# A change to a kernel

A Trainium2 kernel in raw Bass. Each change is traced through the code before it is run; then its result is given, and at the end why.

## The inputs

From the reference program:

~~~python
D_MODEL = 1024
BATCH = 1
SEQ = 256
DEPTH = 2
POOL_WIDTH = D_MODEL // 2
N_POOL_GROUPS = 4
POOL_GROUP_DIM = POOL_WIDTH // N_POOL_GROUPS
POOL_WINDOWS = (2, 4, 8, 16)
HGRN_WIDTH = D_MODEL // 2
HGRN_EXPAND = 128
HGRN_HEADS = HGRN_WIDTH // HGRN_EXPAND
HGRN_HK = HGRN_HEADS * HGRN_EXPAND
HGRN_HEAD_V = HGRN_WIDTH // HGRN_HEADS
CHUNK = 64
N_BRANCHES = 2
OFF_Q = POOL_WIDTH
OFF_F = OFF_Q + HGRN_HK
OFF_I = OFF_F + HGRN_HK
OFF_G = OFF_I + HGRN_WIDTH
OFF_GATES = OFF_G + HGRN_WIDTH
IN_COLS = OFF_GATES + N_BRANCHES * D_MODEL
D_FF_DENSE = 2816
N_EXPERTS = 8
TOP_K = 2
D_FF_EXPERT = 3584
N_DENSE = (DEPTH + 1) // 2
N_MOE = DEPTH // 2
EPS = 1e-6
LB_FLOOR = 1e-30
kernel_name = "hybrid_pool_hgrn2_gated_moe_trunk"
_drawn_inputs = setup_inputs
def setup_inputs(seed: int = 0) -> dict:
    key = jax.random.key(seed)
    ks = jax.random.split(key, 24)
    f32 = jnp.float32
    def w(k, shape, fan_in):
        return jax.random.normal(k, shape, f32) * (fan_in ** -0.5)
    def gain(k, shape):
        return 1.0 + 0.05 * jax.random.normal(k, shape, f32)
    return {
        "x": jax.random.normal(ks[0], (BATCH, SEQ, D_MODEL), f32),
        "attn_norm_w": gain(ks[1], (DEPTH, D_MODEL)),
        "w_in": w(ks[2], (DEPTH, D_MODEL, IN_COLS), D_MODEL),
        "gate_bias": 0.01 * jax.random.normal(ks[3], (DEPTH, N_BRANCHES * D_MODEL), f32),
        "pool_w": w(ks[4], (DEPTH, N_POOL_GROUPS, POOL_GROUP_DIM, POOL_GROUP_DIM), POOL_GROUP_DIM),
        "pool_scale": gain(ks[5], (DEPTH, POOL_WIDTH)),
        "pool_up": w(ks[6], (DEPTH, POOL_WIDTH, D_MODEL), POOL_WIDTH),
        "hgrn_lower_bounds": 0.5 * jax.random.normal(ks[7], (DEPTH, HGRN_HK), f32),
        "hgrn_norm_w": gain(ks[8], (DEPTH, HGRN_HEAD_V)),
        "hgrn_up": w(ks[9], (DEPTH, HGRN_WIDTH, D_MODEL), HGRN_WIDTH),
        "w_out": w(ks[10], (DEPTH, D_MODEL, D_MODEL), D_MODEL),
        "ffn_norm_w": gain(ks[11], (DEPTH, D_MODEL)),
        "dense_w_gate": w(ks[12], (N_DENSE, D_MODEL, D_FF_DENSE), D_MODEL),
        "dense_w_up": w(ks[13], (N_DENSE, D_MODEL, D_FF_DENSE), D_MODEL),
        "dense_w_down": w(ks[14], (N_DENSE, D_FF_DENSE, D_MODEL), D_FF_DENSE),
        "moe_router": w(ks[15], (N_MOE, D_MODEL, N_EXPERTS), D_MODEL),
        "moe_w_gate": w(ks[16], (N_MOE, N_EXPERTS, D_MODEL, D_FF_EXPERT), D_MODEL),
        "moe_w_up": w(ks[17], (N_MOE, N_EXPERTS, D_MODEL, D_FF_EXPERT), D_MODEL),
        "moe_w_down": w(ks[18], (N_MOE, N_EXPERTS, D_FF_EXPERT, D_MODEL), D_FF_EXPERT),
        "final_norm_w": gain(ks[19], (D_MODEL,)),
    }
def setup_inputs(seed=0):
    import zlib
    import numpy as np
    out = dict(_drawn_inputs(seed))
    spreads = {}
    factors = {'gate_bias': 4.382}
    for name, (base, spread) in spreads.items():
        noise = np.random.default_rng([zlib.crc32(name.encode()), seed]).standard_normal(out[name].shape)
        drawn = base * np.exp(spread * noise) if base else spread * noise
        out[name] = __import__('jax').numpy.asarray(drawn.astype(out[name].dtype))
    for name, factor in factors.items():
        out[name] = (out[name] * factor).astype(out[name].dtype)
    return out
~~~

## The kernel

This version passes the check below. Parts that the changes do not touch are left out, as marked.

~~~python
from contextlib import ExitStack
import concourse.bass as bass
from concourse import mybir
F32 = mybir.dt.float32
F32R = mybir.dt.float32r
I32 = mybir.dt.int32
U32 = mybir.dt.uint32
ALU = mybir.AluOpType
ACT = mybir.ActivationFunctionType
AX_X = mybir.AxisListType.X
P = 128
T = 256
TH = T // P
D = 1024
KT = D // P
DEPTH = 2
HEADS = 4
POOL_TILES = 4
WINDOWS = (2, 4, 8, 16)
PAD = 16
F_DENSE = 2816
N_EXP = 8
# ... lines 23 to 28 left out
LN_EXP = "natural_log_exp_and_others"
UNIT = 2048
SPLITS = 3
POOL_QUARTERS = 2
POOL_QUARTERS_EXP = 1
GROUP = 512
GT = GROUP // P
CAP = 96
MAX_EXTRA = (2 * T) // (CAP + 1)
ITEMS = N_EXP + MAX_EXTRA
COLS = ITEMS + 1
LEVELS = ["diag", "cross"] + [64, 32, 16, 8, 4, 2, 1]
NL = len(LEVELS)
C_ATTN, C_FFN, C_BIAS, C_PSCALE, C_LB, C_HNORM, C_ROWS = 0, 16, 32, 64, 72, 80, 82
# ... lines 43 to 48 left out
DENSE = dense_groups(F_DENSE)
# ... lines 50 to 57 left out
def plan():
    jobs, units, ahead = {}, [], {}
    a_units = [0]
    def job(*key):
        jobs[key if len(key) > 1 else key[0]] = len(jobs)
        event(*key)
    def event(*key):
        ahead[key if len(key) > 1 else key[0]] = len(units) + SPLITS
    def chunk(name, l, c, parts, keys, last="job", value=None):
        for key in keys:
            job(*key)
        for part in range(parts):
            if part < parts - 1:
                a_units[0] += 1
                units.append((name, l, c, part, "unit", a_units[0]))
            else:
                units.append((name, l, c, part, last, keys[-1] if last == "job" else value))
        for key in keys:
            ahead[key] = len(units) - 1 + SPLITS
        if last == "down":
            ahead["down", c] = len(units) - 1 + SPLITS
    job("params")
    for i in range(4):
# ... lines 81 to 94 stand in the diff
        job("norm", l, 1)
        if l == 0:
            for kind, i in swiglu_order(DENSE):
# ... lines 98 to 105 left out
                else:
                    chunk("dense_d", l, i, full, [], "down", i + 1)
# ... lines 108 to 115 stand in the diff
          hgrn_norm_w, hgrn_up, w_out, ffn_norm_w, dense_w_gate, dense_w_up, dense_w_down,
          moe_router, moe_w_gate, moe_w_up, moe_w_down, final_norm_w, out):
    JOB, UNITS, AHEAD, A_LOOP = plan()
    U_LOOP = len(UNITS)
    UNIT_OF = {u[:4]: n for n, u in enumerate(UNITS)}
# ... lines 121 to 126 left out
    for kind, i, part in MOE:
# ... lines 128 to 144 left out
    with ExitStack() as ctx:
        def sb(name, shape, dt=F32):
            return ctx.enter_context(nc.sbuf_tensor(name, shape, dt))
        def sem(name):
            return ctx.enter_context(nc.semaphore(name))
# ... lines 150 to 152 left out
        xT = sb("xT", [P, KT, T])
# ... lines 154 to 158 left out
        gates_mem = sb("gates_mem", [P, 16 * T])
        G = sb("G", [P, HEADS, T])
        og_mem = sb("og_mem", [P, HEADS * T])
        v_tok = sb("v_tok", [P, TH, HEADS * P])
        e_mem = sb("e_mem", [P, 2, HEADS * T])
        score_mem = sb("score_mem", [P, 3 * 512])
        th_mem = sb("th_mem", [P, 4 * T])
        masks = sb("masks", [P, NL - 2, P])
        ident = sb("ident", [P, P])
# ... lines 168 to 170 left out
        before = sb("before", [P, P])
        scan_keep = sb("scan_keep", [P, T])
        rows = sb("rows", [C_ROWS, P])
        cols = sb("cols", [P, C_ROWS])
        half_bias = sb("half_bias", [P, 32])
        half_hnorm = sb("half_hnorm", [P, DEPTH])
        lb = sb("lb", [P, DEPTH, HEADS])
# ... lines 178 to 180 left out
        lb_tmp = sb("lb_tmp", [P, 4, HEADS])
        eps = sb("eps", [P, 1])
        poolw = sb("poolw", [P, POOL_TILES, P])
        rms_ln = sb("rms_ln", [P, T])
        rstd = sb("rstd", [P, T])
        inv_pos = sb("inv_pos", [P, POOL_TILES, PAD])
        pool_head = sb("pool_head", [P, POOL_TILES, PAD])
# ... lines 188 to 195 left out
        n_items = sb("n_items", [P, 1], I32)
        fin = sb("fin", [P, 6])
        n_zero = sb("n_zero", [P, 1])
        h_full = qk_mem[:, :].rearrange("p (k t) -> p k t", k=KT)
        sq = e_mem[:, :, :].rearrange("p a (k t) -> p (a k) t", t=T)
        qT = qk_mem[:, 0:HEADS * T].rearrange("p (h t) -> p h t", h=HEADS)
        kT = qk_mem[:, HEADS * T:].rearrange("p (h t) -> p h t", h=HEADS)
        gates = gates_mem[:, :].rearrange("p (k t) -> p k t", k=16)
        og = og_mem[:, :].rearrange("p (h t) -> p h t", h=HEADS)
# ... lines 205 to 215 stand in the diff
        x_tok = gates_mem[:, TH * D:].rearrange("p (a d) -> p a d", a=TH)
        def tiles_of(mem, n=KT, at=0):
            return mem[:, at:at + n * T].rearrange("p (k t) -> p k t", k=n)
        h_parts = tiles_of(a_hi), tiles_of(a_lo)
        mix_parts = tiles_of(b_hi, 4), tiles_of(b_lo, 4)
# ... lines 221 to 230 left out
        at = [0]
# ... lines 232 to 241 left out
        gap = scratch(TH)
        gap_e = scratch(TH)
        gap_1 = scratch(TH)
        w1 = scratch(TH)
        w2 = scratch(TH)
        hot1 = scratch(TH, 8).rearrange("p (a e) -> p a e", a=TH)
        hot2 = scratch(TH, 8).rearrange("p (a e) -> p a e", a=TH)
        wt1 = scratch(TH, 8).rearrange("p (a e) -> p a e", a=TH)
        wt2 = scratch(TH, 8).rearrange("p (a e) -> p a e", a=TH)
        chosen = scratch(TH, 8).rearrange("p (a e) -> p a e", a=TH)
        comb = scratch(TH, 8).rearrange("p (a e) -> p a e", a=TH)
# ... lines 253 to 270 left out
        job_bank = [ctx.enter_context(nc.psum_tensor(f"job_bank{i}", [P, 512], F32)) for i in range(4)]
        acc = [ctx.enter_context(nc.psum_tensor(f"acc{i}", [P, 512], F32)) for i in range(4)]
# ... lines 273 to 281 left out
        mix_hi_ready = sem("mix_hi_ready")
        mix_ready = sem("mix_ready")
        o_full_ready = sem("o_full_ready")
        o_hi_ready = sem("o_hi_ready")
        merged_full_ready = sem("merged_full_ready")
# ... lines 287 to 292 stand in the diff
        out_taken = sem("out_taken")
# ... lines 294 to 296 left out
        poolw_landed = sem("poolw_landed")
# ... lines 298 to 300 left out
        job_done = sem("job_done")
        job_taken = [sem(f"job_taken{i}") for i in range(4)]
        down_done = sem("down_done")
        lb_max_ready = sem("lb_max_ready")
        lb_exp_ready = sem("lb_exp_ready")
# ... lines 306 to 315 left out
        win_ready = sem("win_ready")
        pooled_ready = sem("pooled_ready")
# ... lines 318 to 329 left out
        gap_ready = sem("gap_ready")
        gap_exp_ready = sem("gap_exp_ready")
        chosen_ready = sem("chosen_ready")
        tables_ready = sem("tables_ready")
# ... lines 334 to 342 left out
        pool_step = sem("pool_step")
        dve_step = sem("dve_step")
        def done(eng, n):
            eng.wait_ge(job_done, n + 1)
        def taken(eng, n):
            eng.wait_ge(job_taken[n % 4], n // 4 + 1)
        def bank_free(eng, n):
            if n >= 4:
                taken(eng, n - 4)
# ... lines 352 to 375 left out
            def feed(limit):
                while fed[0] < min(limit, U_LOOP):
                    split_one(fed[0])
                    fed[0] += 1
# ... lines 380 to 382 left out
            def feed(limit):
                while fed[0] < limit:
                    c = fed[0]
                    if c < ITEM_UNITS:
                        split_item(c, it)
                    else:
                        with eng.If(n_reg > it + 1):
                            split_item(c - ITEM_UNITS, it + 1)
                    fed[0] += 1
# ... lines 392 to 397 left out
        def kf(mem, s, width=GROUP):
# ... lines 399 to 468 left out
        def _(pool):
            steps = [0]
            def step(ins):
                steps[0] += 1
                ins.then_inc(pool_step, 1)
            def settle():
                pool.wait_ge(pool_step, steps[0])
# ... lines 476 to 515 left out
            def lo_part(n, it=None):
                m = n if it is None else it * ITEM_UNITS + n
                q = UNIT // 4 * (4 - (POOL_QUARTERS if it is None else POOL_QUARTERS_EXP))
                s, b = n % RING, n % SPLITS
                pool.wait_ge(hi_done, m + 1)
                g.tensor_tensor(w_lo[:, b, q:], ring[:, s, q:], w_hi[:, b, q:].bitcast(F32), ALU.subtract
                                ).then_inc(lo_pool, 1)
# ... lines 523 to 543 left out
            pool.wait_ge(tables_ready, 1)
            n_reg = pool.value_load(n_items[0:1, 0:1], min_val=N_EXP, max_val=ITEMS)
            with pool.Fori(0, n_reg) as it:
# ... lines 547 to 552 stand in the diff
            def bank(n):
                return job_bank[n % 4]
            def hi_part(n, it=None, freed=None):
                if it is None:
                    landed_wait(act, n)
                    if n >= SPLITS:
                        unit_freed(act, n - SPLITS) if freed is None else freed()
                else:
                    landed_wait(act, n, it)
# ... lines 562 to 568 stand in the diff
                a, k0 = i // 2, 4 * (i % 2)
# ... lines 570 to 577 stand in the diff
                    ks = slice(2 * i, 2 * i + 2)
# ... lines 579 to 582 left out
                    elif l == 0:
                        for j in (i // 2, 2 + i // 2):
                            taken(act, JOB["x_in", j])
# ... lines 586 to 591 stand in the diff
                                     ).then_inc(job_taken[n % 4], 1)
                taken(act, n)
                nc.scalar.activation(rstd[:], rms_ln[:], ACT.Exp, scale=-0.5).then_inc(rstd_ready, 1)
                if (l, w) != (DEPTH - 1, 1):
# ... lines 596 to 601 stand in the diff
                done(act, n)
                nc.scalar.activation(th[:, n % 4, :], bank(n)[:, 0:T], ACT.Tanh, scale=0.5).then_inc(th_ready, 1)
            for l in range(DEPTH):
# ... lines 605 to 616 left out
                for a in range(TH):
# ... lines 618 to 620 left out
                    nc.scalar.activation(v_tok[:, a, :], bank(n)[:], ACT.Copy).then_inc(job_taken[n % 4], 1)
                for j in range(POOL_TILES):
                    n = JOB["u", l, j]
# ... lines 624 to 642 stand in the diff
                for c in range(4):
# ... lines 644 to 647 left out
                    for j in range(4 * c, 4 * c + 4):
                        n = JOB["gate", l, j]
                        feed(AHEAD["gate", l, j])
                        done(act, n)
# ... lines 652 to 661 stand in the diff
# ... lines 662 to 666 left out
                for i in range(2):
                    act.wait_ge(o_ln, 2 * l + i + 1)
                    nc.scalar.activation(e_mem[:, 0, i * 512:(i + 1) * 512], e_mem[:, 0, i * 512:(i + 1) * 512],
                                         ACT.Exp, scale=-0.5).then_inc(o_rstd_ready, 1)
                for i in range(2):
                    act.wait_ge(o_full_ready, 2 * l + i + 1)
# ... lines 673 to 680 stand in the diff
                norm(l, 1)
                if l == 0:
# ... lines 683 to 688 left out
                    for j in range(sum(DENSE)):
# ... lines 690 to 692 left out
                        if j >= 1:
# ... lines 694 to 721 stand in the diff
# ... lines 722 to 750 left out
        def _(dve):
            v = nc.vector
            steps = [0]
            def step(ins):
                steps[0] += 1
                ins.then_inc(dve_step, 1)
            def settle():
                dve.wait_ge(dve_step, steps[0])
            def bank(n):
                return job_bank[n % 4]
            def lo_part(n, it=None):
                m = n if it is None else it * ITEM_UNITS + n
                q = UNIT // 4 * (4 - (POOL_QUARTERS if it is None else POOL_QUARTERS_EXP))
                s, b = n % RING, n % SPLITS
                dve.wait_ge(hi_done, m + 1)
                v.tensor_tensor(w_lo[:, b, 0:q], ring[:, s, 0:q], w_hi[:, b, 0:q].bitcast(F32), ALU.subtract
                                ).then_inc(lo_dve, 1)
            def lo_of(parts, full, at):
                return v.tensor_tensor(parts[1][at], full, parts[0][at].bitcast(F32), ALU.subtract)
# ... lines 770 to 804 left out
# ... lines 805 to 811 stand in the diff
                def lo(k):
                    dve.wait_ge(h_hi_ready, at + k + 1)
                    sl = (slice(None), k, slice(None))
                    lo_of(h_parts, h_full[sl], sl).then_inc(h_ready, 1)
                for k in range(KT):
                    c = (C_FFN if w else C_ATTN) + KT * l + k
                    v.scalar_tensor_tensor(out=h_full[:, k, :], in0=xT[:, k, :], scalar=cols[:, c:c + 1], in1=rstd[:],
                                           op0=ALU.mult, op1=ALU.mult).then_inc(h_full_ready, 1)
                    if k >= 1 and not last:
# ... lines 821 to 829 stand in the diff
            for l in range(DEPTH):
                norm(l, 0)
# ... lines 832 to 838 stand in the diff
# ... lines 839 to 843 left out
                    v.scalar_tensor_tensor(out=kT[:, j, :], in0=expf[:, j, :], scalar=half_one_lb[:, l, j:j + 1],
# ... lines 845 to 856 stand in the diff
                    v.tensor_tensor_scan(G[:, j, :], scan_keep[:], sig[:, j, :], 0.0, ALU.mult, ALU.add
                                         ).then_inc(gsum_ready, 1)
                dve.wait_ge(gsum_ready, HEADS * (l + 1))
# ... lines 860 to 881 left out
                def take(lev):
# ... lines 883 to 892 left out
                    for a in range(TH):
# ... lines 894 to 898 left out
# ... lines 899 to 927 stand in the diff
# ... lines 928 to 932 left out
# ... lines 933 to 939 stand in the diff
                        feed(AHEAD[name, l, i] - (i < 2))
                        done(dve, n)
                        g = gates_mem[:, first * T + i * 512:first * T + (i + 1) * 512]
# ... lines 943 to 951 stand in the diff
                    step(v.scalar_tensor_tensor(out=o_full[:, i * 512:(i + 1) * 512], in0=acc[i][:],
# ... lines 953 to 955 left out
                for i in range(2):
                    part = o_full[:, i * 512:(i + 1) * 512]
                    v.tensor_tensor(part, part, og_mem[:, i * 512:(i + 1) * 512], ALU.mult).then_inc(o_full_ready, 1)
                for i in range(2):
                    dve.wait_ge(o_hi_ready, 2 * l + i + 1)
# ... lines 961 to 966 stand in the diff
                    lo_of(merged_parts, gates[sl], sl).then_inc(merged_ready, 1)
# ... lines 968 to 985 left out
                if l == 0:
# ... lines 987 to 1006 left out
                    for i in range(4):
# ... lines 1008 to 1013 stand in the diff
            taken(dve, n)
# ... lines 1015 to 1023 left out
            for a in range(TH):
                step(v.tensor_scalar(hot1[:, a, :], iota_e[:], top_f[:, a, 0:1], None, ALU.is_equal))
# ... lines 1026 to 1043 stand in the diff
            step(v.tensor_scalar(rank1, bank(n)[:, 0:16].rearrange("p (a e) -> p a e", a=TH), 1.0, None, ALU.add))
            v.tensor_copy(count, bank(n)[:, 16:24]).then_inc(job_taken[n % 4], 1)
# ... lines 1046 to 1053 left out
            step(v.tensor_tensor(over, over1, over2, ALU.add))
# ... lines 1055 to 1060 stand in the diff
                                        op1=ALU.subtract))
# ... lines 1062 to 1101 left out
            def tokens_lo(first):
                for i in range(2):
                    dve.wait_ge(xe_hi_ready, first + (i + 1))
# ... lines 1105 to 1112 stand in the diff
            dve.wait_ge(xe_ready, 2)
            v.memset(gap, 0.0).then_inc(pair_taken[1], 1)
# ... lines 1115 to 1162 left out
        def _(pe):
            def bank(n):
                return job_bank[n % 4]
# ... lines 1166 to 1192 left out
            def norm(l, w):
                n = JOB["norm", l, w]
                bank_free(pe, n)
                for k in range(KT):
                    if k % 2 == 0:
                        pe.wait_ge(sq_ready, KT // 2 * (2 * l + w) + k // 2 + 1)
# ... lines 1199 to 1205 stand in the diff
                    b = split(name, l, c, part)
# ... lines 1207 to 1212 stand in the diff
                            kk = part * per + k
                            if h_wait and j == 0:
# ... lines 1215 to 1219 left out
                        if part == parts - 1 and name != "dense_g":
# ... lines 1221 to 1234 stand in the diff
                            ds = slice((2 * i + h) * P, (2 * i + h + 1) * P)
                            for k in range(2):
                                kk = 2 * part + k
                                mm = three(bank(n)[:, h * T:(h + 1) * T], ((hi[:, k, ds], lo[:, k, ds]),
                                                                           (src[0][:, kk, :], src[1][:, kk, :])),
                                           kk == 0 and h == 0, kk == 3, skip_group_check=True)
                        if part == 1:
                            mm.then_inc(job_done, 1)
                    if part == 0:
                        mm.then_inc(unit_done, 1)
            def level(l, lev):
                if lev >= 2:
                    pe.wait_ge(level_taken, 2 * (NL * l + lev - 1))
                if LEVELS[lev] != "diag":
                    pe.wait_ge(scaled_ready, 2 * ((NL - 1) * l + lev))
                e = e_mem[:, lev % 2, :].rearrange("p (h t) -> p h t", h=HEADS)
                pair = acc[2 * (lev % 2)], acc[2 * (lev % 2) + 1]
                for hd in range(HEADS):
                    for a in range(1 if LEVELS[lev] == "cross" else TH):
                        ts = slice(a * P, (a + 1) * P)
                        if LEVELS[lev] == "diag":
                            s_op, t_op = kT[:, hd, ts], qT[:, hd, ts]
                        elif LEVELS[lev] == "cross":
                            s_op, t_op = e[:, hd, 0:P], e[:, hd, P:T]
                        else:
                            s_op, t_op = e[:, hd, ts], e[:, hd, ts]
                        mm = nc.tensor.matmul(pair[a][:, hd * P:(hd + 1) * P], s_op, t_op, start=True, stop=True)
                mm.then_inc(level_done, 1)
            for l in range(DEPTH):
# ... lines 1264 to 1269 left out
                for part in range(2):
                    b = split("v", l, 0, part)
                    for a in range(TH):
# ... lines 1273 to 1280 left out
                        if part == 1:
# ... lines 1282 to 1296 stand in the diff
                        for q in range(HEADS):
                            taken(pe, JOB["q", l, q])
# ... lines 1299 to 1306 stand in the diff
                for hd in range(HEADS):
# ... lines 1308 to 1311 left out
                    nc.tensor.matmul(o_b, v_tok[:, 0, hs], score_x[:, hd, :], start=True, stop=False)
# ... lines 1313 to 1322 stand in the diff
                    project("w_out", l, c, [("w_out", l, 4 * c + j) for j in range(4)], merged_parts,
                            h_wait=(lambda k: pe.wait_ge(merged_ready, 4 * l + k // 2 + 1)) if c == 0 else None)
# ... lines 1325 to 1352 left out
            for a in range(TH):
                for k in range(KT):
                    if a == 0:
                        pe.wait_ge(h_full_ready, KT * (2 * DEPTH - 1) + k + 1)
# ... lines 1357 to 1371 stand in the diff
            pe.wait_ge(chosen_ready, 1)
            b = bank(n)
            nc.tensor.matmul(b[:, 0:8], before[:], chosen[:, 0, :], start=True, stop=True)
            nc.tensor.matmul(b[:, 8:16], ones[:], chosen[:, 0, :], start=True, stop=False)
# ... lines 1376 to 1381 stand in the diff
                        mm = nc.tensor.matmul(job_bank[2 + k // 4][:, (k % 4) * CAP:(k % 4 + 1) * CAP],
# ... lines 1383 to 1387 left out
            for n in range(len(JOB) - 4, len(JOB)):
# ... lines 1389 to 1394 stand in the diff
                def split_i(kind, i, part):
# ... lines 1396 to 1476 left out
~~~

## The check

Each version is built for the chip and then run in the instruction-level simulator with its race detector on. The run must end, and the outputs must be finite and agree with the reference within bounds. A version can fail by a data race, a semaphore race, a deadlock, NaN or inf, wrong values, a read of memory that it has not written, or a refusal by the build. The simulator fills memory that was never written with NaN and refuses most reads of bytes that still belong to an earlier tile.

## Change 1, to the kernel above

~~~diff
--- before.py
+++ after.py
@@ -81,14 +81,16 @@
         job("x_in", i)
     for l in range(DEPTH):
         job("norm", l, 0)
-        for name, n in (("f", 4), ("q", 4), ("v", 2), ("u", 4), ("g", 4)):
+        for name, n in (("f", 4), ("q", 4), ("v", 2), ("u", 4)):
             chunk(name, l, 0, 2, [(name, l, j) for j in range(n)])
-        for j in range(POOL_TILES):
-            job("mix", l, j)
         for c in range(4):
             chunk("gate", l, c, 2, [("gate", l, 4 * c + j) for j in range(4)])
+            if c == 0:
+                for j in range(POOL_TILES):
+                    job("mix", l, j)
+        chunk("g", l, 0, 2, [("g", l, j) for j in range(4)])
+        event("o", l)
         chunk("pool_up", l, 0, 2, [("y_pool", l, j) for j in range(4)])
-        event("o", l)
         chunk("hgrn_up", l, 0, 2, [("y_hgrn", l, j) for j in range(4)])
         for c in range(2):
             chunk("w_out", l, c, 2, [("w_out", l, 4 * c + j) for j in range(4)])
@@ -108,8 +110,6 @@
     job("logits")
     for i in range(4):
         job("h_tok", i)
-    for i in range(4):
-        job("x_tok", i)
     job("ranks")
     return jobs, units, ahead, a_units[0]
 def build(nc, x, attn_norm_w, w_in, gate_bias, pool_w, pool_scale, pool_up, hgrn_lower_bounds,
@@ -205,11 +205,12 @@
         expf = e_mem[:, 0, :].rearrange("p (h t) -> p h t", h=HEADS)
         sig = e_mem[:, 1, :].rearrange("p (h t) -> p h t", h=HEADS)
         PW = POOL_TILES * (PAD + T)
-        pu, pb, pc = (gates_mem[:, i * PW:(i + 1) * PW].rearrange("p (g t) -> p g t", g=POOL_TILES) for i in range(3))
+        pu, pb, pc = (m.rearrange("p (g t) -> p g t", g=POOL_TILES) for m in
+                      (gates_mem[:, 16 * T - PW:], score_mem[:, 0:PW], gates_mem[:, 16 * T - 2 * PW:16 * T - PW]))
         th = th_mem[:, :].rearrange("p (b t) -> p b t", b=4)
         score = score_mem[:, 0:TH * HEADS * P].rearrange("p (a h t) -> p a h t", a=TH, h=HEADS)
         score_x = score_mem[:, 1024:1536].rearrange("p (h t) -> p h t", h=HEADS)
-        mixed = score_mem[:, 0:POOL_TILES * T].rearrange("p (g t) -> p g t", g=POOL_TILES)
+        mixed = og_mem[:, :].rearrange("p (g t) -> p g t", g=POOL_TILES)
         o_sq = th_mem
         o_full = e_mem[:, 1, :]
         h_tok = gates_mem[:, 0:TH * D].rearrange("p (a d) -> p a d", a=TH)
@@ -287,6 +288,8 @@
         merged_hi_ready = sem("merged_hi_ready")
         hid_hi_ready = sem("hid_hi_ready")
         hid_ready = sem("hid_ready")
+        x_tok_done = sem("x_tok_done")
+        x_tok_taken = sem("x_tok_taken")
         turned = sem("turned")
         xe_hi_ready = sem("xe_hi_ready")
         xe_ready = sem("xe_ready")
@@ -547,6 +550,7 @@
                 feeder_i(pool, it, n_reg, lambda c, i: lo_part(U_LOOP + c, i))(ITEM_UNITS + SPLITS)
         @block.scalar
         def _(act):
+            nc.scalar.preload_act_table_set(LN_EXP)
             act.dma_start(poolw[:], pool_w[0].rearrange("g c d -> c g d")).then_inc(poolw_landed, 16)
             act.dma_start(router[:], moe_router[0].rearrange("(k p) e -> p k e", p=P)).then_inc(router_landed, 16)
             act.wait_ge(consts, 1)
@@ -562,7 +566,6 @@
                     unit_freed_i(act, n - U_LOOP - SPLITS, it)
                 nc.scalar.activation(w_hi[:, n % SPLITS, :], ring[:, n % RING, :], ACT.Copy).then_inc(hi_done, 1)
             feed = feeder(act, hi_part)
-            feed(SPLITS)
             for i in range(4):
                 n = JOB["x_in", i]
                 done(act, n)
@@ -570,8 +573,6 @@
                 nc.scalar.activation(xT[:, k0:k0 + 4, a * P:(a + 1) * P],
                                      bank(n)[:].rearrange("p (k t) -> p k t", k=4), ACT.Copy
                                      ).then_inc(job_taken[n % 4], 1)
-            act.wait_ge(lb_max_ready, 1)
-            nc.scalar.activation(lb_tmp[:, 0:2, :], lb[:, :, :], ACT.Exp).then_inc(lb_exp_ready, 1)
             def norm(l, w):
                 nc.scalar.preload_act_table_set(LN_EXP)
                 for i in range(KT // 2):
@@ -586,6 +587,10 @@
                     else:
                         act.wait_ge(x_ready, i + 1)
                     nc.scalar.activation(sq[:, ks, :], xT[:, ks, :], ACT.Square).then_inc(sq_ready, 1)
+                if (l, w) == (0, 0):
+                    act.wait_ge(lb_max_ready, 1)
+                    nc.scalar.activation(lb_tmp[:, 0:2, :], lb[:, :, :], ACT.Exp).then_inc(lb_exp_ready, 1)
+                    feed(1)
                 n = JOB["norm", l, w]
                 done(act, n)
                 nc.scalar.activation(rms_ln[:], bank(n)[:, 0:T], ACT.Ln, bias=eps[:, 0:1]
@@ -596,6 +601,8 @@
                     for k in range(KT):
                         act.wait_ge(h_full_ready, KT * (2 * l + w) + k + 1)
                         nc.scalar.activation(h_parts[0][:, k, :], h_full[:, k, :], ACT.Copy).then_inc(h_hi_ready, 1)
+                        if (l, w, k) == (0, 0, 3):
+                            feed(2)
             def tanh_half(*key):
                 n = JOB[key]
                 feed(AHEAD[key])
@@ -624,19 +631,6 @@
                     feed(AHEAD["u", l, j])
                     done(act, n)
                     nc.scalar.activation(pu[:, j, PAD:], bank(n)[:, 0:T], ACT.Copy).then_inc(job_taken[n % 4], 1)
-                for j in range(HEADS):
-                    tanh_half("g", l, j)
-                for j in range(POOL_TILES):
-                    n = JOB["mix", l, j]
-                    c = C_PSCALE + POOL_TILES * l + j
-                    done(act, n)
-                    nc.scalar.activation(mixed[:, j, :], bank(n)[:, 0:T], ACT.Copy, scale=cols[:, c:c + 1]
-                                         ).then_inc(job_taken[n % 4], 1)
-                if l + 1 < DEPTH:
-                    act.dma_start(poolw[:], pool_w[l + 1].rearrange("g c d -> c g d")).then_inc(poolw_landed, 16)
-                for j in range(POOL_TILES):
-                    taken(act, JOB["mix", l, j])
-                    nc.scalar.activation(mix_parts[0][:, j, :], mixed[:, j, :], ACT.Copy).then_inc(mix_hi_ready, 1)
                 def level_exp(lev):
                     act.wait_ge(arg_ready, 2 * ((NL - 1) * l + lev))
                     nc.scalar.activation(e_mem[:, lev % 2, :], e_mem[:, lev % 2, :], ACT.Exp).then_inc(exp_ready, 1)
@@ -652,10 +646,26 @@
                         nc.scalar.activation(gates[:, j, :], bank(n)[:, 0:T], ACT.Tanh, scale=0.5,
                                              bias=half_bias[:, 16 * l + j:16 * l + j + 1]
                                              ).then_inc(job_taken[n % 4], 1)
-                feed(UNIT_OF["pool_up", l, 0, 0] + SPLITS)
+                    if c == 0:
+                        for j in range(POOL_TILES):
+                            n = JOB["mix", l, j]
+                            c = C_PSCALE + POOL_TILES * l + j
+                            done(act, n)
+                            nc.scalar.activation(mixed[:, j, :], bank(n)[:, 0:T], ACT.Copy, scale=cols[:, c:c + 1]
+                                                 ).then_inc(job_taken[n % 4], 1)
+                        if l + 1 < DEPTH:
+                            act.dma_start(poolw[:], pool_w[l + 1].rearrange("g c d -> c g d")).then_inc(poolw_landed, 16)
+                        for j in range(POOL_TILES):
+                            taken(act, JOB["mix", l, j])
+                            nc.scalar.activation(mix_parts[0][:, j, :], mixed[:, j, :], ACT.Copy).then_inc(mix_hi_ready, 1)
+                feed(UNIT_OF["g", l, 0, 0] + SPLITS)
                 level_exp(NL - 1)
+                for j in range(HEADS):
+                    tanh_half("g", l, j)
                 nc.scalar.preload_act_table_set(LN_EXP)
                 feed(AHEAD["o", l])
+                for j in range(HEADS):
+                    taken(act, JOB["g", l, j])
                 for i in range(2):
                     act.wait_ge(o_done, 2 * l + i + 1)
                     nc.scalar.activation(o_sq[:, i * 512:(i + 1) * 512], acc[i][:], ACT.Square
@@ -673,8 +683,10 @@
                     nc.scalar.activation(o_parts[0][:, 2 * i:2 * i + 2, :],
                                          o_full[:, i * 512:(i + 1) * 512].rearrange("p (h t) -> p h t", h=2), ACT.Copy
                                          ).then_inc(o_hi_ready, 1)
-                feed(AHEAD["y_hgrn", l, 0])
+                feed(AHEAD["y_hgrn", l, 0] - 1)
                 for i in range(4):
+                    if i == 1:
+                        feed(AHEAD["y_hgrn", l, 0])
                     act.wait_ge(merged_full_ready, 4 * l + i + 1)
                     nc.scalar.activation(merged_parts[0][:, 2 * i:2 * i + 2, :], gates[:, 2 * i:2 * i + 2, :], ACT.Copy
                                          ).then_inc(merged_hi_ready, 1)
@@ -694,28 +706,31 @@
                             hid_hi(j - 1)
                     hid_hi(sum(DENSE) - 1)
                     feed(AHEAD["down", len(DENSE) - 1])
-            for name, dst in (("h_tok", h_tok), ("x_tok", x_tok)):
-                for i in range(4):
-                    n = JOB[name, i]
-                    done(act, n)
-                    nc.scalar.activation(dst[:, i // 2, (i % 2) * 512:(i % 2) * 512 + 512], bank(n)[:], ACT.Copy
-                                         ).then_inc(job_taken[n % 4], 1)
-                if name == "h_tok":
-                    act.wait_ge(gap_ready, 1)
-                    nc.scalar.activation(gap_e, gap, ACT.Exp).then_inc(gap_exp_ready, 1)
+            for c in range(SPLITS):
+                hi_part(U_LOOP + c)
+            for i in range(4):
+                n = JOB["h_tok", i]
+                done(act, n)
+                nc.scalar.activation(h_tok[:, i // 2, (i % 2) * 512:(i % 2) * 512 + 512], bank(n)[:], ACT.Copy
+                                     ).then_inc(job_taken[n % 4], 1)
+            act.wait_ge(gap_ready, 1)
+            nc.scalar.activation(gap_e, gap, ACT.Exp).then_inc(gap_exp_ready, 1)
+            nc.scalar.preload_act_table(ACT.Tanh)
+            for i in range(4):
+                act.wait_ge(x_tok_done, i + 1)
+                nc.scalar.activation(x_tok[:, i // 2, (i % 2) * 512:(i % 2) * 512 + 512], acc[i][:], ACT.Copy
+                                     ).then_inc(x_tok_taken, 1)
             act.dma_start(qk_mem[:, 0:D], final_norm_w.rearrange("(o d) -> o d", o=1).to_broadcast([P, D])
                           ).then_inc(fnw_landed, 16)
-            act.wait_ge(tables_ready, 1)
-            n_reg = act.value_load(n_items[0:1, 0:1], min_val=N_EXP, max_val=ITEMS)
             def tokens_hi():
                 for i in range(2):
                     nc.scalar.activation(xe_parts[0][:, 4 * i:4 * i + 4, :],
                                          job_bank[2 + i][:, 0:4 * CAP].rearrange("p (k c) -> p k c", k=4), ACT.Copy
                                          ).then_inc(xe_hi_ready, 1)
-            for c in range(SPLITS):
-                hi_part(U_LOOP + c)
             act.wait_ge(pair_done, 1)
             tokens_hi()
+            act.wait_ge(tables_ready, 1)
+            n_reg = act.value_load(n_items[0:1, 0:1], min_val=N_EXP, max_val=ITEMS)
             with act.Fori(0, n_reg) as it:
                 feed_i = feeder_i(act, it, n_reg, lambda c, i: hi_part(U_LOOP + c, i))
                 def hidden_hi(i):
@@ -805,7 +820,7 @@
             v.tensor_scalar(half_one_lb[:], one_lb[:], 0.5, None, ALU.mult).then_inc(params_ready, 1)
             def norm(l, w):
                 if (l, w) == (0, 0):
-                    feed(SPLITS)
+                    feed(1)
                 dve.wait_ge(rstd_ready, 2 * l + w + 1)
                 last = (l, w) == (DEPTH - 1, 1)
                 at = KT * (2 * l + w)
@@ -821,9 +836,9 @@
                         lo(k - 1)
                 if not last:
                     lo(KT - 1)
-            def twice_silu(dst, name, l, j):
+            def twice_silu(dst, name, l, j, ahead=0):
                 n = JOB[name, l, j]
-                feed(AHEAD[name, l, j])
+                feed(AHEAD[name, l, j] - ahead)
                 dve.wait_ge(th_ready, TH_OF[name, l, j] + 1)
                 v.scalar_tensor_tensor(out=dst, in0=th[:, n % 4, :], scalar=1.0, in1=bank(n)[:, 0:T],
                                        op0=ALU.add, op1=ALU.mult).then_inc(job_taken[n % 4], 1)
@@ -832,7 +847,7 @@
                 if l == 0:
                     dve.wait_ge(params_ready, 1)
                     dve.wait_ge(consts, 2)
-                for j in range(HEADS):
+                def forget(j):
                     feed(AHEAD["f", l, j])
                     taken(dve, JOB["f", l, j])
                     step(v.tensor_scalar(expf[:, j, :], expf[:, j, :], EXP_CEIL, None, ALU.min))
@@ -845,12 +860,14 @@
                                            in1=sig[:, j, :], op0=ALU.mult, op1=ALU.mult).then_inc(key_ready, 1)
                     v.tensor_scalar(sig[:, j, :], sig[:, j, :], one_lb[:, l, j:j + 1], lb_floor[:, l, j:j + 1],
                                     ALU.mult, ALU.add).then_inc(forget_ready, 1)
-                    if j % 2:
-                        feed(AHEAD["q", l, 0] - (j == 1))
                 for k in range(KT):
                     dve.wait_ge(h_ready, KT * 2 * l + k + 1)
+                for j in range(HEADS - 1):
+                    forget(j)
+                feed(AHEAD["q", l, 0] - 1)
                 for j in range(HEADS):
-                    twice_silu(qT[:, j, :], "q", l, j)
+                    twice_silu(qT[:, j, :], "q", l, j, ahead=1)
+                forget(HEADS - 1)
                 feed(AHEAD["q", l, 3] + 1)
                 dve.wait_ge(logf_ready, l + 1)
                 for j in range(HEADS):
@@ -899,29 +916,22 @@
                         ins.then_inc(level_taken, 1)
                 arguments(1)
                 feed(AHEAD["u", l, 3])
-                dve.wait_ge(win_ready, l + 1)
-                step(v.tensor_tensor(pool_head[:, 0::2, :], pb[:, 0::2, PAD:2 * PAD], inv_pos[:, 0::2, :], ALU.mult))
-                step(v.tensor_tensor(pool_head[:, 1::2, :], pc[:, 1::2, PAD:2 * PAD], inv_pos[:, 1::2, :], ALU.mult))
-                settle()
-                v.tensor_tensor(pu[:, :, PAD:2 * PAD], pool_head[:], pu[:, :, PAD:2 * PAD], ALU.subtract
-                                ).then_inc(pooled_ready, 1)
-                for g, w in enumerate(WINDOWS):
-                    src = (pb, pc)[g % 2]
-                    v.scalar_tensor_tensor(out=pu[:, g, 2 * PAD:], in0=src[:, g, 2 * PAD:], scalar=1.0 / w,
-                                           in1=pu[:, g, 2 * PAD:], op0=ALU.mult, op1=ALU.subtract
-                                           ).then_inc(pooled_ready, 1)
-                for j in range(HEADS):
-                    twice_silu(og[:, j, :], "g", l, j)
-                for j in range(POOL_TILES):
-                    dve.wait_ge(mix_hi_ready, POOL_TILES * l + j + 1)
-                    sl = (slice(None), j, slice(None))
-                    lo_of(mix_parts, mixed[sl], sl).then_inc(mix_ready, 1)
-                dve.wait_ge(mix_ready, POOL_TILES * (l + 1))
+                def pooled():
+                    dve.wait_ge(win_ready, l + 1)
+                    step(v.tensor_tensor(pool_head[:, 0::2, :], pb[:, 0::2, PAD:2 * PAD], inv_pos[:, 0::2, :], ALU.mult))
+                    step(v.tensor_tensor(pool_head[:, 1::2, :], pc[:, 1::2, PAD:2 * PAD], inv_pos[:, 1::2, :], ALU.mult))
+                    settle()
+                    v.tensor_tensor(pu[:, :, PAD:2 * PAD], pool_head[:], pu[:, :, PAD:2 * PAD], ALU.subtract
+                                    ).then_inc(pooled_ready, 1)
+                    for g, w in enumerate(WINDOWS):
+                        src = (pb, pc)[g % 2]
+                        v.scalar_tensor_tensor(out=pu[:, g, 2 * PAD:], in0=src[:, g, 2 * PAD:], scalar=1.0 / w,
+                                               in1=pu[:, g, 2 * PAD:], op0=ALU.mult, op1=ALU.subtract
+                                               ).then_inc(pooled_ready, 1)
                 for j in range(HEADS):
                     taken(dve, JOB["q", l, j])
-                    taken(dve, JOB["g", l, j])
                 for c in range(5):
-                    first = UNIT_OF["gate", l, c, 0] if c < 4 else UNIT_OF["pool_up", l, 0, 0]
+                    first = UNIT_OF["gate", l, c, 0] if c < 4 else UNIT_OF["g", l, 0, 0]
                     if c > 0:
                         arguments(2 * c)
                         if 2 * c + 1 < NL:
@@ -933,7 +943,20 @@
                     if 2 * c + 1 < NL:
                         scale_qk(2 * c + 1)
                         feed(first + 1 + SPLITS)
+                    if c == 0:
+                        pooled()
+                    if c == 2:
+                        for j in range(POOL_TILES):
+                            dve.wait_ge(mix_hi_ready, POOL_TILES * l + j + 1)
+                            sl = (slice(None), j, slice(None))
+                            lo_of(mix_parts, mixed[sl], sl).then_inc(mix_ready, 1)
                 take(NL - 1)
+                dve.wait_ge(mix_ready, POOL_TILES * (l + 1))
+                for j in range(HEADS):
+                    twice_silu(og[:, j, :], "g", l, j)
+                for j in range(HEADS):
+                    taken(dve, JOB["g", l, j])
+                feed(AHEAD["o", l])
                 def twice_gated(name, first):
                     for i in range(4):
                         n = JOB[name, l, i]
@@ -943,9 +966,6 @@
                         v.scalar_tensor_tensor(out=g, in0=g, scalar=1.0, in1=bank(n)[:], op0=ALU.add, op1=ALU.mult
                                                ).then_inc(job_taken[n % 4], 1)
                         yield i
-                for _ in twice_gated("y_pool", 0):
-                    pass
-                feed(AHEAD["o", l])
                 for i in range(2):
                     dve.wait_ge(o_sq_ready, 2 * l + i + 1)
                     dve.wait_ge(o_rstd_ready, 2 * l + i + 1)
@@ -961,6 +981,8 @@
                     sl = (slice(None), slice(2 * i, 2 * i + 2), slice(None))
                     lo_of(o_parts, o_full[:, i * 512:(i + 1) * 512].rearrange("p (h t) -> p h t", h=2), sl
                           ).then_inc(o_ready, 1)
+                for _ in twice_gated("y_pool", 0):
+                    pass
                 def merged_lo(i):
                     dve.wait_ge(merged_hi_ready, 4 * l + i + 1)
                     sl = (slice(None), slice(2 * i, 2 * i + 2), slice(None))
@@ -1008,6 +1030,8 @@
                         v.tensor_tensor(xT[:, 2 * i:2 * i + 2, :], acc[i][:].rearrange("p (d t) -> p d t", d=2),
                                         xT[:, 2 * i:2 * i + 2, :], ALU.add).then_inc(x_ready, 1)
                     dve.wait_ge(x_ready, 4)
+            lo_part(U_LOOP)
+            lo_part(U_LOOP + 1)
             n = JOB["logits"]
             done(dve, n)
             v.tensor_copy(lg, bank(n)[:, 0:16].rearrange("p (a e) -> p a e", a=TH)).then_inc(job_taken[n % 4], 1)
@@ -1026,18 +1050,7 @@
                 step(v.tensor_scalar(hot2[:, a, :], iota_e[:], top_f[:, a, 1:2], None, ALU.is_equal))
             settle()
             v.tensor_tensor(chosen, hot1, hot2, ALU.add).then_inc(chosen_ready, 1)
-            dve.wait_ge(gap_exp_ready, 1)
-            step(v.tensor_scalar(gap_1, gap_e, 1.0, None, ALU.add))
-            settle()
-            step(v.reciprocal(w1, gap_1))
-            settle()
-            step(v.tensor_tensor(w2, w1, gap_e, ALU.mult))
-            settle()
-            for a in range(TH):
-                step(v.tensor_scalar(wt1[:, a, :], hot1[:, a, :], w1[:, a:a + 1], None, ALU.mult))
-                step(v.tensor_scalar(wt2[:, a, :], hot2[:, a, :], w2[:, a:a + 1], None, ALU.mult))
-            settle()
-            step(v.tensor_tensor(comb, wt1, wt2, ALU.add))
+            lo_part(U_LOOP + 2)
             step(v.memset(ones8, 1.0))
             n = JOB["ranks"]
             done(dve, n)
@@ -1055,6 +1068,18 @@
             settle()
             for a in range(TH):
                 v.tensor_scalar(sel[:, a, :], iota_c[:], rank1[:, a, 0:1], None, ALU.is_equal).then_inc(sel_ready, 1)
+            dve.wait_ge(gap_exp_ready, 1)
+            step(v.tensor_scalar(gap_1, gap_e, 1.0, None, ALU.add))
+            settle()
+            step(v.reciprocal(w1, gap_1))
+            settle()
+            step(v.tensor_tensor(w2, w1, gap_e, ALU.mult))
+            settle()
+            for a in range(TH):
+                step(v.tensor_scalar(wt1[:, a, :], hot1[:, a, :], w1[:, a:a + 1], None, ALU.mult))
+                step(v.tensor_scalar(wt2[:, a, :], hot2[:, a, :], w2[:, a:a + 1], None, ALU.mult))
+            settle()
+            step(v.tensor_tensor(comb, wt1, wt2, ALU.add))
             step(v.tensor_tensor_scan(cum, ones8, over, 0.0, ALU.mult, ALU.add))
             settle()
             step(v.scalar_tensor_tensor(out=start, in0=cum, scalar=float(N_EXP), in1=over, op0=ALU.add,
@@ -1105,8 +1130,6 @@
                     sl = (slice(None), slice(4 * i, 4 * i + 4), slice(None))
                     lo_of(xe_parts, job_bank[2 + i][:, 0:4 * CAP].rearrange("p (k c) -> p k c", k=4), sl
                           ).then_inc(xe_ready, 1)
-            for c in range(SPLITS):
-                lo_part(U_LOOP + c)
             v.memset(sel_wT[:, 0, :], 0.0).then_inc(pair_taken[0], 1)
             v.memset(sel_wT[:, 1, :], 0.0).then_inc(out_taken, 4)
             tokens_lo(0)
@@ -1199,7 +1222,7 @@
                     mm = nc.tensor.matmul(bank(n)[:, 0:T], mean_d[:], sq[:, k, :], start=(k == 0), stop=(k == KT - 1))
                 mm.then_inc(job_done, 1)
                 keep_warm(8)
-            def project(name, l, c, keys, src, width=GROUP, at=0, h_wait=None, free=True, kts=KT):
+            def project(name, l, c, keys, src, width=GROUP, at=0, h_wait=None, free=True, kts=KT, between={}):
                 per = UNIT // width
                 parts = kts // per
                 for part in range(parts):
@@ -1207,6 +1230,8 @@
                     hi, lo = kf(w_hi, b, width), kf(w_lo, b, width)
                     for j, key in enumerate(keys):
                         n = JOB[key]
+                        if (part, j) in between:
+                            between[part, j]()
                         if part == 0 and free:
                             bank_free(pe, n)
                         for k in range(per):
@@ -1221,14 +1246,14 @@
                             mm.then_inc(job_done, 1)
                     if part < parts - 1 or name == "dense_g":
                         mm.then_inc(unit_done, 1)
-            def project_up(name, l, key, src, between=None):
+            def project_up(name, l, key, src, between={}):
                 for part in range(2):
-                    if part == 1 and between:
-                        between()
                     b = split(name, l, 0, part)
                     hi, lo = fd(w_hi, b), fd(w_lo, b)
                     for i in range(4):
                         n = JOB[key, l, i]
+                        if (part, i) in between:
+                            between[part, i]()
                         if part == 0:
                             bank_free(pe, n)
                         for h in range(2):
@@ -1282,15 +1307,7 @@
                             mm.then_inc(job_done, 1)
                     if part == 0:
                         mm.then_inc(unit_done, 1)
-                for name in "ug":
-                    project(name, l, 0, [(name, l, j) for j in range(4)], h_parts)
-                pe.wait_ge(pooled_ready, 5 * (l + 1))
-                pe.wait_ge(poolw_landed, 16 * (l + 1))
-                for g in range(POOL_TILES):
-                    n = JOB["mix", l, g]
-                    bank_free(pe, n)
-                    nc.tensor.matmul(bank(n)[:, 0:T], poolw[:, g, :], pu[:, g, PAD:], start=True, stop=True
-                                     ).then_inc(job_done, 1)
+                project("u", l, 0, [("u", l, j) for j in range(4)], h_parts)
                 for c in range(4):
                     project("gate", l, c, [("gate", l, 4 * c + j) for j in range(4)], h_parts)
                     if c == 0:
@@ -1299,8 +1316,15 @@
                         pe.wait_ge(key_ready, HEADS * (l + 1))
                     level(l, 2 * c)
                     level(l, 2 * c + 1)
-                pe.wait_ge(mix_ready, POOL_TILES * (l + 1))
-                project_up("pool_up", l, "y_pool", mix_parts, between=lambda: level(l, NL - 1))
+                    if c == 0:
+                        pe.wait_ge(pooled_ready, 5 * (l + 1))
+                        pe.wait_ge(poolw_landed, 16 * (l + 1))
+                        for g in range(POOL_TILES):
+                            n = JOB["mix", l, g]
+                            bank_free(pe, n)
+                            nc.tensor.matmul(bank(n)[:, 0:T], poolw[:, g, :], pu[:, g, PAD:], start=True, stop=True
+                                             ).then_inc(job_done, 1)
+                project("g", l, 0, [("g", l, j) for j in range(4)], h_parts, between={(1, 0): lambda: level(l, NL - 1)})
                 pe.wait_ge(level_taken, 2 * NL * (l + 1))
                 for j in range(TH):
                     taken(pe, JOB["v", l, j])
@@ -1313,10 +1337,13 @@
                     mm = nc.tensor.matmul(o_b, v_tok[:, 1, hs], score[:, 1, hd, :], start=False, stop=True)
                     if hd % 2:
                         mm.then_inc(o_done, 1)
-                for i in range(2):
+                def o_mean(i):
                     pe.wait_ge(o_sq_ready, 2 * l + i + 1)
                     nc.tensor.matmul(acc[2 + i][:], mean_h[:], o_sq[:, i * 512:(i + 1) * 512], start=True, stop=True
                                      ).then_inc(o_mean_done, 1)
+                pe.wait_ge(mix_ready, POOL_TILES * (l + 1))
+                project_up("pool_up", l, "y_pool", mix_parts,
+                           between={(0, 2): lambda: o_mean(0), (0, 3): lambda: o_mean(1)})
                 pe.wait_ge(o_ready, 2 * (l + 1))
                 project_up("hgrn_up", l, "y_hgrn", o_parts)
                 for c in range(2):
@@ -1357,15 +1384,16 @@
                     mm = nc.tensor.matmul(bank(n)[:, a * N_EXP:(a + 1) * N_EXP], h_full[:, k, a * P:(a + 1) * P],
                                           router[:, k, :], start=(k == 0), stop=(k == KT - 1))
             mm.then_inc(job_done, 1)
-            for name, src in (("h_tok", h_full), ("x_tok", xT)):
-                for i in range(4):
-                    n = JOB[name, i]
-                    bank_free(pe, n)
-                    for k in range(4):
-                        kk = (i % 2) * 4 + k
-                        mm = nc.tensor.transpose(bank(n)[:, k * P:(k + 1) * P],
-                                                 src[:, kk, (i // 2) * P:(i // 2 + 1) * P], ident[:])
-                    mm.then_inc(job_done, 1)
+            def token_major(dst, src, i):
+                for k in range(4):
+                    kk = (i % 2) * 4 + k
+                    mm = nc.tensor.transpose(dst[:, k * P:(k + 1) * P],
+                                             src[:, kk, (i // 2) * P:(i // 2 + 1) * P], ident[:])
+                return mm
+            for i in range(4):
+                n = JOB["h_tok", i]
+                bank_free(pe, n)
+                token_major(bank(n), h_full, i).then_inc(job_done, 1)
             n = JOB["ranks"]
             bank_free(pe, n)
             pe.wait_ge(consts, 2)
@@ -1376,6 +1404,8 @@
             nc.tensor.matmul(b[:, 8:16], before[:], chosen[:, 1, :], start=False, stop=True)
             nc.tensor.matmul(b[:, 16:24], ones[:], chosen[:, 0, :], start=True, stop=False)
             nc.tensor.matmul(b[:, 16:24], ones[:], chosen[:, 1, :], start=False, stop=True).then_inc(job_done, 1)
+            for i in range(4):
+                token_major(acc[i], xT, i).then_inc(x_tok_done, 1)
             def gather():
                 for k in range(KT):
                     for a in range(TH):
@@ -1389,6 +1419,7 @@
                 taken(pe, n)
             pe.wait_ge(sel_ready, TH)
             gather()
+            pe.wait_ge(x_tok_taken, 4)
             pe.wait_ge(tables_ready, 1)
             n_reg = pe.value_load(n_items[0:1, 0:1], min_val=N_EXP, max_val=ITEMS)
             with pe.Fori(0, n_reg) as it:
~~~

### Trace

1. Hunks in order.
- `plan()`: `g` moves after the gate chunks, the `mix` jobs move after gate chunk 0, `event("o", l)` precedes `pool_up`, and the `x_tok` jobs vanish.
- Views: `pu` is gates_mem 3008:4096, `pc` is 1920:3008, `pb` is score_mem 0:1088, and `mixed` is og_mem.
- New semaphores `x_tok_done` and `x_tok_taken`.
- Scalar: table preloads, `feed(SPLITS)` split into `feed(1)`/`feed(2)`, the bound exponential moved, mix moved into c == 0, g moved after `level_exp(NL - 1)`, x_tok copied from `acc`, loop units split earlier.
- Vector: smaller feeds, `forget(3)` after q, `pooled()` inside c == 0, mix lo at c == 2, y_pool after o, weight arithmetic after `sel`, loop lo parts earlier.
- Tensor: `between` dictionaries, mix after level 1, `o_mean` inside `pool_up`, x_tok transposes into `acc[i]`, and a wait on `x_tok_taken`.

2. Banks. Do the reordered jobs keep their bank partners? Per layer the order is u(4), gate 0..3, mix(4), gate 4..15, g(4), y_pool(4), y_hgrn(4). Each mix job waits on the gate job four before it, taken by ScalarE. Gate 4..7 wait on mix, taken by ScalarE just after `done(act, n)`. y_pool waits on g, taken by `twice_silu`, and VectorE runs those four before its o work. Tensor order equals job order: u, gate 0, levels 0 and 1, mix, gates 1 to 3, g, o, pool_up. The bank chain has no cycle.

3. Start-up feeds. Can the smaller feeds starve each other? ScalarE does `feed(1)` after the squares, and VectorE does `feed(1)` at the head of norm, so hi_done >= 1 is met without rstd. The moved exponential waits on `lb_max_ready`; the squares before it need only xT. ScalarE's `feed(2)` waits on `h_full_ready` 4, which VectorE produces after its own `feed(1)`. The first f limit is 1 + 3 = 4: unit 3 needs unit 0 freed, whose VectorE lo share is already made. This closes on unit numbers.

4. `forget(3)` after q. VectorE now waits for q's tanh before `forget_ready` reaches 4(l+1). Does ScalarE demand all four before q's tanh? Its f/q order and the logarithm lie in left-out lines, so no printed line shows a cycle. q's units 2 and 3 are covered by `AHEAD["f", l, j]` = 4, so q's matmuls do not need the later feed. `kT` and `qT` overlay `h_full`; all KT waits on `h_ready` now precede the first `forget`, so those writes follow the lo reads.

5. Pool views against gates. Can a gate write destroy live pooling data? Gate chunk c covers columns 1024c to 1024c+1024. Chunk 0 is 0:1024, below `pc` at 1920. Chunk 1 reaches 1024:2048 and touches `pc`; chunks 2 and 3 touch `pc` and `pu`. ScalarE reaches chunk 1 only after `done(act, n)` for four mix jobs. Those follow `pe.wait_ge(pooled_ready, 5 * (l + 1))`, and the mix matmuls are the last readers of `pu`. Ordered.

6. `pb` against `score` and `score_x`. `pb` 0:1088 overlaps all of `score` and 64 columns of `score_x`. VectorE reads `pb` in `pooled()` at c == 0. The calls of `take` inside the loop are left out; the loop has to handle levels 0 to 7, with `take(NL - 1)` after it, and `level(l, 2)` needs level 0 taken. The printed lines at c == 0 show no `take` before `pooled()`. A take after it is a VectorE write after a VectorE read of the same bytes; a VectorE `feed` whose `hi_done` ScalarE gives only after `done(act, n)` on mix would cover it, since mix follows `pooled_ready`, but the lines before the `take` calls are left out. GpSimd's part is joined by `win_ready`. In layer 1, the u jobs follow layer 0's o matmuls, the last readers of score. GpSimd's pad writes are left out.

7. `mixed` in og_mem. ScalarE writes it, copies it to hi after `taken(act, JOB["mix", l, j])`, and VectorE makes lo at c == 2 after `mix_hi_ready`. `twice_silu(og...)` follows `wait_ge(mix_ready, ...)`, which covers both readers. Layer 1's `mixed` comes long after layer 0's `og` reads, through o_full, merged and w_out.

8. The inner `c = C_PSCALE + ...` rebinds the loop variable. Is `c` used afterwards in that trip? The block is last in the body, and `range` rebinds c to 1. Harmless.

9. Gate c = 0 as a handshake. VectorE feeds to first+4, so up to gate 1 part 1. ScalarE's `AHEAD["gate", l, 0]` is also first+4, so it splits those before its mix wait. The last one needs gate 0 part 0 freed, which does not need mix. VectorE then runs `pooled()`, PE gets `pooled_ready`, and mix follows. At c = 4 both engines use g's first unit + 3. No cycle in printed lines.

10. g, o and pool_up. Level 8 sits at (1, 0) of g and writes acc 0 and 1; o waits for `level_taken` before reusing them. `AHEAD["o"]` reaches hgrn_up part 0, which needs g part 1 freed, already passed by PE. `o_mean` at (0, 2) waits for `o_sq`, which ScalarE makes after `o_done` from an earlier PE instruction and after g is taken. It uses acc 2 and 3, not the open y_pool banks. `o_sq` overlays th_mem, guarded by the four `taken(act, JOB["g", l, j])`.

11. hgrn feeds. `AHEAD["y_hgrn"] - 1` ends at w_out 0 part 0, which needs pool_up part 1 freed. VectorE asks for one more unit only at i = 2, by which time merged 0 exists and ScalarE's i == 1 feed can run. It closes.

12. Tail. x_tok transposes write fp32 128-column blocks into acc 0..3; ScalarE reads after `x_tok_done` i+1. PE waits `x_tok_taken` 4 before the item loop, so acc is free and x_tok is written before loop output exists. The last four jobs are now h_tok 1..3 and ranks, still one per bank, so `taken(pe, n)` still frees job_bank 2 and 3 before `gather()`. The `final_norm_w` DMA over `h_full` follows ScalarE's `done` on h_tok, so PE's reads are finished.

13. VectorE tail. `lo_part(U_LOOP)` waits on `hi_done`; ScalarE makes those three splits before h_tok, without needing logits. `gap_exp_ready` is waited after `sel`; ScalarE's exponential needs `gap_ready` only. Every step in the moved weight chain keeps its `settle()`, and `comb` is covered by the settle after the scan. The removed `x_tok` keys have no remaining printed use.

14. Weighing. No printed line gives a certain fault. The riskiest new access is `pb` in score_mem: `dve.wait_ge(win_ready, l + 1)` covers GpSimd's part, and what orders VectorE's own reads before the score writes rests on left-out lines. What remains is ScalarE's unseen f/q/logarithm order, which could make step 4 a deadlock, and GpSimd's unseen waits. The forecast is a pass.

Verdict before the run: it passes the check (chance of passing: 77 in 100).

### Result

The version passed the check.

## Why change 1 passed

A near version failed with a data race:

~~~text
RaceCondition: Single-core race (core 0)
WRITE(gates_mem) without proper synchronization with prior op READ(gates_mem) which is Pool instruction #57, but this WRITE is only synchronized with Pool instructions through #53.
Prior Instruction I-1056 :  PL TensorTensor wait:S[pool_step]>=39 out=[dt.float32@gates_mem_set+1104:[[4096, 128], [272, 4], [1, 256]]] in=[dt.float32@gates_mem_set+16:[[4096, 128], [272, 4], [1, 256]], dt.float32@gates_mem_set+15:[[4096, 128], [272, 4], [1, 256]]] op=AluOpType.add  update:S[pool_step]++1
[cut]
~~~

From that version to this one:

~~~diff
--- before.py
+++ after.py
@@ -206,5 +206,6 @@
         sig = e_mem[:, 1, :].rearrange("p (h t) -> p h t", h=HEADS)
         PW = POOL_TILES * (PAD + T)
-        pu, pb, pc = (gates_mem[:, i * PW:(i + 1) * PW].rearrange("p (g t) -> p g t", g=POOL_TILES) for i in range(3))
+        pu, pb, pc = (m.rearrange("p (g t) -> p g t", g=POOL_TILES) for m in
+                      (gates_mem[:, 16 * T - PW:], score_mem[:, 0:PW], gates_mem[:, 16 * T - 2 * PW:16 * T - PW]))
         th = th_mem[:, :].rearrange("p (b t) -> p b t", b=4)
         score = score_mem[:, 0:TH * HEADS * P].rearrange("p (a h t) -> p a h t", a=TH, h=HEADS)
~~~

The change moves `mix` behind gate chunk 0, so ScalarE writes `gates[:, 0:4, :]`, columns 0:1024, while pooling may still be running. The earlier passing kernel was protected by order: ScalarE did `done(act, n)` for all four mix jobs, which follow `pooled_ready`, before any gate write.

The line that keeps the new order right is the view: `gates_mem[:, 16 * T - PW:]` puts `pu` at 3008:4096, `pc` at 1920:3008, and `pb` goes to `score_mem[:, 0:PW]`. Chunk 0 then touches none of them. Chunk 1, 1024:2048, is the first to reach `pc`, and comes after the mix waits, which PE posts only behind `pe.wait_ge(pooled_ready, 5 * (l + 1))`.

The near version kept `pu` at 0:1088 and `pb` at 1088:2176. Its message shows Pool #57 (I-1056) reading `gates_mem` from +16 and +15, which is `pu`, and writing +1104, which is `pb` + 16, while a write was ordered only through Pool #53. The cut message does not name the writer; likely it is a chunk 0 `ACT.Tanh`. The deciding rule comes from the message: a write must be ordered behind an earlier read of the same bytes.

The trace in hindsight. Step 5 decided it: chunk 0 ends at 1024, below `pc` at 1920, and chunk 1 waits for mix. Its "chunks 2 and 3 touch `pc` and `pu`" holds only jointly, since chunk 3, 3072:4096, touches `pu` alone. Step 14 ranked `pb` in `score_mem` as riskiest, while the near run broke at `pu` under the gates, which step 5 had closed.

Step 4 (f, q and logarithm order), step 6 (`take` calls, pad writes), the c = 4 VectorE feed in step 9 and merged 0 in step 11 rested on left-out lines. The pass settles those doubts for the simulator run; it settles nothing about a chip.

To carry over. When a producer is moved ahead of a consumer whose completion used to order it, recompute the column ranges of every view sharing that buffer, and check that the first overlapping write still comes after a wait covering the other engines' reads.
